# A change to a kernel

A Trainium2 kernel in Tile for eight cores. Each change is traced through the code before it is run; then its result is given, and at the end why.

## The inputs

From the reference program:

~~~python
D_MODEL = 1024
BATCH = 1
SEQ = 256
DEPTH = 1
DA_HEADS = 4
DA_HD = 64
DA_WIDTH = DA_HEADS * 2 * DA_HD
ML_HEADS = 4
ML_HD = 128
ML_WIDTH = ML_HEADS * ML_HD
CONV_W = 4
CHUNK = 64
Q_BLOCK = 128
N_GROUPS = 4
EXPERTS_PER_GROUP = 8
TOP_K = 2
D_EXPERT = 256
EPS = 1e-6
IN_SIZES = (DA_WIDTH, DA_WIDTH, DA_WIDTH,
            2 * ML_WIDTH, ML_WIDTH, ML_WIDTH,
            2 * ML_HEADS,
            D_MODEL, D_MODEL)
N_IN = sum(IN_SIZES)
kernel_name = 'hybrid_diffattn_mlstm_hmoe_adaln'
_drawn_inputs = setup_float32
def setup_float32(seed: int = 0) -> dict:
    key = jax.random.key(0)
    ks = jax.random.split(key, 32)
    L, D, G, E, F = DEPTH, D_MODEL, N_GROUPS, EXPERTS_PER_GROUP, D_EXPERT
    nrm = lambda k, shape, s: jax.random.normal(k, shape, jnp.float32) * s
    f_bias = jnp.broadcast_to(jnp.linspace(3.0, 6.0, ML_HEADS, dtype=jnp.float32), (L, ML_HEADS))
    b_if = jnp.concatenate([nrm(ks[5], (L, ML_HEADS), 0.1),
                            f_bias + nrm(ks[6], (L, ML_HEADS), 0.1)], axis=-1)
    return {
        'x': nrm(ks[0], (BATCH, SEQ, D), 1.0),
        'c': nrm(ks[1], (BATCH, D), 1.0),
        'w_ada': nrm(ks[2], (L, D, 6 * D), 0.5 * D ** -0.5),
        'b_ada': nrm(ks[3], (L, 6 * D), 0.01),
        'norm1': 1.0 + nrm(ks[4], (L, D), 0.02),
        'w_in': nrm(ks[7], (L, D, N_IN), D ** -0.5),
        'b_if': b_if,
        'conv_w': nrm(ks[8], (L, CONV_W, 2 * ML_WIDTH), CONV_W ** -0.5),
        'conv_b': nrm(ks[9], (L, 2 * ML_WIDTH), 0.01),
        'lam_q1': nrm(ks[10], (L, DA_HD), 0.1),
        'lam_k1': nrm(ks[11], (L, DA_HD), 0.1),
        'lam_q2': nrm(ks[12], (L, DA_HD), 0.1),
        'lam_k2': nrm(ks[13], (L, DA_HD), 0.1),
        'diff_norm': 1.0 + nrm(ks[14], (L, 2 * DA_HD), 0.02),
        'mlstm_norm': 1.0 + nrm(ks[15], (L, ML_HD), 0.02),
        'w_br_a': nrm(ks[16], (L, DA_WIDTH, D), DA_WIDTH ** -0.5),
        'w_br_m': nrm(ks[17], (L, ML_WIDTH, D), ML_WIDTH ** -0.5),
        'w_out': nrm(ks[18], (L, D, D), D ** -0.5),
        'norm2': 1.0 + nrm(ks[19], (L, D), 0.02),
        'w_rg': nrm(ks[20], (L, D, G), D ** -0.5),
        'b_rg': nrm(ks[21], (L, G), 0.01),
        'w_re': nrm(ks[22], (L, D, G * E), D ** -0.5),
        'b_re': nrm(ks[23], (L, G * E), 0.01),
        'w_e1': nrm(ks[24], (L, G, E, D, F), D ** -0.5),
        'w_e3': nrm(ks[25], (L, G, E, D, F), D ** -0.5),
        'w_e2': nrm(ks[26], (L, G, E, F, D), F ** -0.5),
        'norm_f': 1.0 + nrm(ks[27], (D,), 0.02),
    }
def setup_float32(seed=0):
    import zlib
    import numpy as np
    out = dict(_drawn_inputs(seed))
    spreads = {}
    factors = {'b_ada': 4.398,
     'norm1': 6.064,
     'conv_b': 64.0,
     'lam_q1': 8.0,
     'lam_q2': 4.417,
     'diff_norm': 8.0,
     'mlstm_norm': 8.0,
     'norm2': 4.487,
     'b_rg': 8.0,
     'b_re': 8.0,
     'norm_f': 9.676}
    for name, (base, spread) in spreads.items():
        noise = np.random.default_rng([zlib.crc32(name.encode()), seed]).standard_normal(out[name].shape)
        drawn = base * np.exp(spread * noise) if base else spread * noise
        out[name] = __import__('jax').numpy.asarray(drawn.astype(out[name].dtype))
    for name, factor in factors.items():
        out[name] = (out[name] * factor).astype(out[name].dtype)
    return out
def setup_inputs():
    return {k: jnp.asarray(v).astype(jnp.bfloat16) for k, v in setup_float32(0).items()}
~~~

## The kernel

This version passes the check below. Parts that the changes do not touch are left out, as marked.

~~~python
import numpy as np
import ml_dtypes
from concourse import mybir
import concourse.bass as bass
F32 = mybir.dt.float32
BF = mybir.dt.bfloat16
F16 = mybir.dt.float16
AF = mybir.ActivationFunctionType
ALU = mybir.AluOpType
AX = mybir.AxisListType
EPS = 1e-6
TAGS = {
    "w2": "A", "htf0": "B", "gt2b": "B", "htf1": "B1", "h2g": "B1", "x_sb": "C", "h2row": "K", "XT": "D", "wada1": "D",
    "eo": "E", "og_": "F", "w_g": "G", "ym": "G",  "fo": "I",
    "xo": "I", "hT": "K", "yr5": "C", "junk2": "L", "gth": "N", "sl": "N", "xg": "K", "w_head": "E",
"t1": "qk", "t2": "W", "o2": "cvx", "h2b": "Pm", "h2": "U", "x2": "raw", "xa": "og", "xs2": "og2",
    "ktmp": "Pt", "dq": "cv", "dk": "th", "sc": "qk", "pr": "W", "A": "Pm", "At": "Pt", "p1": "U",
}
CAP = 64
ALLC = ("core_a", "core_b", "hbm")
GROUPS = [list(range(8))]
def input_shard_spec():
    return {
        "w_ada": (None, ALLC, None),
        "c": (None, ALLC),
        "w_e1": (None, None, ALLC, None, None),
        "w_e3": (None, None, ALLC, None, None),
        "w_e2": (None, None, ALLC, None, None),
    }
def _core_tables():
    s = np.arange(128)
    tabs = np.zeros((8, 128, 640), np.float32)
    small = np.zeros((8, 128, 2), np.float32)
    ok = s[:, None] >= s[None, :]
    d = (s[:, None] - s[None, :]).astype(np.float32)
    for r in range(8):
        slope = 2.0 ** (-8.0 * ((r >> 1) + 1) / 4)
# ... lines 38 to 42 left out
def _static_tables():
    ident = np.eye(128)
    ones = np.ones((128, 128))
    t16 = np.tile(np.eye(16), (8, 1))
    tri = (np.arange(128)[:, None] < np.arange(128)[None, :]) * 1.0
    iota = np.tile((np.arange(4)[:, None] * 512 + 1 + np.arange(CAP)[None, :]).reshape(-1), (128, 1))
    jbase = np.tile(np.tile(np.arange(4) * 512 + 1.0, 2), (128, 1))
    a = np.concatenate([ident, ones, t16], axis=1).astype(ml_dtypes.bfloat16)
    b = np.concatenate([tri, iota, jbase], axis=1).astype(np.float16)
    return a, b
def kernel(tc, ins, outs):
    nc = tc.nc
    out = outs[0]
    V, S, P, T, SP = nc.vector, nc.scalar, nc.gpsimd, nc.tensor, nc.sync
    ET = mybir.EngineType
    tabs_t, small_t = (nc.inline_tensor(a, name=n) for a, n in zip(_core_tables(), ("tabs_t", "small_t")))
    ca_t, cb_t = (nc.inline_tensor(a, name=n) for a, n in zip(_static_tables(), ("ca_t", "cb_t")))
    def wait_for(ins_, prev):
        tc.add_manual_dep(ins_.ins, prev.ins.name, mybir.DependencyInfo(mybir.DependencyClass.Sync, mybir.DependencyReason.DATA), reason="pace")
    with tc.sbuf_pool(name="sb", bufs=1) as sb, tc.psum_pool(name="ps", bufs=8) as psp, tc.manual_schedule(engines={ET.PE, ET.Activation, ET.SP, ET.DVE}):
        def psum(dt=F32):
            return psp.tile([128, 512 if dt == F32 else 1024], dt, name="pst", tag="ps")
        def tl(shape, dt=F32, name=None):
            return sb.tile(list(shape), dt, name=name, tag=TAGS.get(name, name))
        def warm(n, cols=256):
            ps = psum()
            for _ in range(n):
                T.matmul(ps[:, 0:cols], lhsT=wz[:, 0:128], rhs=wz[:, 0:cols], start=True, stop=True)
# ... lines 71 to 94 left out
        pid = nc.partition_id()
        hh = nc.s_assert_within(pid >> 1, 0, 3, skip_runtime_bounds_check_because="partition_id() is below 8, so half of it is below 4")
        ff = pid & 1
        w_in = ins["w_in"][0].rearrange("(k p) n -> p k n", p=128)
# ... lines 99 to 101 left out
        def load(o, i, eng=SP, depth=4):
            d = eng.dma_start(out=o, in_=i)
            if len(paced) >= depth:
                wait_for(d, paced[-depth])
            paced.append(d)
            return d
        def load_head(i, k0=0, k1=8):
            load(w_head[:, k0:k1, i * 128:(i + 1) * 128], w_in[:, k0:k1, bass.ds(ff * 1536 + hh * 128 + i * 512, 128)])
# ... lines 110 to 114 left out
        V.memset(epsb[:, 1:2], -0.5)
        V.memset(epsb[:, 2:3], -float(CAP))
        def rsqrt_act(o, ss, n, tmp):
            S.activation(tmp, ss, AF.Ln, bias=epsb[0:ss.shape[0], 0:1], scale=1.0 / n)
            S.activation(o, tmp, AF.Exp, scale=-0.5)
        sc_t = tl([128, 4], F32, "sc_t")
        S.activation(sc_t[:, 0:1], c_sb[:], AF.Exp, scale=-1.0)
        V.tensor_scalar(sc_t[:, 1:2], sc_t[:, 0:1], 1.0, None, op0=ALU.add)
        V.reciprocal(sc_t[:, 2:3], sc_t[:, 1:2])
        V.tensor_tensor(sc_t[:, 3:4], c_sb[:], sc_t[:, 2:3], op=ALU.mult)
        cs2 = tl([128, 2], BF, "cs2")
        V.tensor_copy(cs2[:, 0:1], sc_t[:, 3:4])
        V.tensor_tensor(cs2[:, 1:2], sc_t[:, 3:4], cs2[:, 0:1], op=ALU.subtract)
        cf = tl([128, 272], F32, "cf")
        V.tensor_copy(cf[:], ca[:])
# ... lines 130 to 134 left out
        def mod_part(w, nb, name):
            ncol = 16 * nb
            ps = psum()
            for j in range(ncol):
                T.matmul(ps[:, 2 * j:2 * j + 2], lhsT=w[:, j * 128:(j + 1) * 128], rhs=cs2[:], start=True, stop=True)
            part = tl([128, ncol], F32, name + "_part")
            V.tensor_reduce(part[:], ps[:, 0:2 * ncol].rearrange("p (j a) -> p j a", a=2), axis=AX.X, op=ALU.add)
            return part
        def mod_rows(part, nb, name):
            ps2 = psum()
            row = tl([16, nb, 128], F32, name + "_row")
            for b in range(nb):
                T.transpose(ps2[0:16, b * 128:(b + 1) * 128], part[:, b * 16:(b + 1) * 16], identf)
            return row, V.tensor_copy(row[:].rearrange("p b f -> p (b f)"), ps2[0:16, 0:nb * 128])
        def mod_send(part, nb, name):
            row, cp = mod_rows(part, nb, name)
            rec = tl([128, nb, 128], F32, name + "_rec")
            with tc.collective(replica_groups=GROUPS, shared_outs=[rec[:]], sems=1, stream=name) as cc:
                inc = cc.remote_dma_broadcast_einops(rec[:].rearrange("p b f -> p (b f)"), row[:].rearrange("p b f -> p (b f)"), remote_sem=cc.sems[0], repeat="R q f -> S (R q) f")
                cc.wait_inc(cc.sems[0], inc, acquire=[rec[:]])
            return rec, cp
        def mod_sum(rec, nb):
            ps = psum()
            for b in range(nb):
                T.matmul(ps[:, b * 16:(b + 1) * 16], lhsT=rec[:, b, :], rhs=t16f, start=True, stop=True)
            return ps
        warm(13)
        rec1, e1_src = mod_send(mod_part(wada1, 1, "e1"), 1, "e1")
        load_head(1, 0, 4)
# ... lines 164 to 191 left out
        SP.dma_start(out=xo[:], in_=x2d.rearrange("(t s) d -> s t d", t=2)[bass.ds(pid * 16, 16), :, :])
        cb = tl([128, 128 + 4 * CAP + 8], F16, "cb")
        trib, iotab, jbase = cb[:, 0:128], cb[:, 128:128 + 4 * CAP], cb[:, 128 + 4 * CAP:]
        w_br = tl([128, 8, 1024], BF, "w_br")
        for a, n in enumerate(("w_br_a", "w_br_m")):
            src = ins[n][0].rearrange("(k p) n -> p k n", p=128)
            for k in range(4):
                load(w_br[:, 4 * a + k, :], src[:, k, :], depth=4 - a)
        w_out = tl([128, 8, 1024], BF, "w_out")
        src = ins["w_out"][0].rearrange("(k p) n -> p k n", p=128)
# ... lines 202 to 214 left out
        for t in range(2):
            V.tensor_scalar(dg[:, t, 0, :], identb, rs[:, t:t + 1], None, op0=ALU.mult)
        for t in range(2):
            V.scalar_tensor_tensor(dg[:, t, 1, :], in0=identb, scalar=rs[:, t:t + 1], in1=dg[:, t, 0, :], op0=ALU.mult, op1=ALU.subtract)
        psP = psum(BF)
        T.transpose(psP[:, 0:64], prow[0:64, :], identb[0:64, 0:64])
# ... lines 221 to 225 left out
        def htf(k):
            return htfs[k // 4][:, k % 4, :]
        xps = []
        def x_t(k2):
            ps = psum()
            xps.append(ps)
            for kk in range(2):
                k = 2 * k2 + kk
                for t in range(2):
                    for a in range(2):
                        T.matmul(ps[:, kk * 256 + t * 128:kk * 256 + (t + 1) * 128], lhsT=x_sb[:, t, k * 128:(k + 1) * 128],
                                 rhs=dg[:, t, a, :], start=(a == 0), stop=(a == 1))
        warm(20)
        m1 = mod_sum(rec1, 1)
        b1 = tl([128, 8], F32, "b1")
# ... lines 241 to 256 left out
        def proj_a(k, a):
            st = dict(stop=(k == 7 and a == 1), skip_group_check=True)
            first = k == 0 and a == 0
            for t in range(2):
                T.matmul(if_ps[t], lhsT=hT[:, a, k, t * 128:(t + 1) * 128], rhs=wif2[k], start=(first and t == 0), **st)
            T.matmul(q_ps, lhsT=w_head[:, k, 0:128], rhs=hT[:, a, k, :], start=first, **st)
            T.matmul(k_ps, lhsT=w_head[:, k, 128:256], rhs=hT[:, a, k, :], start=first, **st)
        def h_lo(k):
            (P if k in (2, 5) else V).tensor_tensor(hT[:, 1, k, :], htf(k), hT[:, 0, k, :], op=ALU.subtract)
        for k in range(8):
            src = xps[k // 2][:, (k % 2) * 256:(k % 2) * 256 + 256]
            S.activation(htf(k), src, AF.Identity, bias=b1[:, k:k + 1], scale=s1[:, k:k + 1])
            V.tensor_copy(hT[:, 0, k, :], htf(k))
            if k > 0:
# ... lines 271 to 279 left out
        rowb = tl([128, 556], F32, "rowb")
        S.copy(rowb[:, 0:512], rb1[:, 0:512])
        V.tensor_copy(rowb[:, 512:556], rb2)
        V.tensor_copy(cT[:], psP[:, 64:74])
# ... lines 284 to 288 left out
        for a in range(2):
            P.tensor_scalar(gain[:, 1 + a, :], rowb[:, a * 128:(a + 1) * 128], smallc[:, a:a + 1], None, op0=ALU.mult)
        P.tensor_tensor(gain[:, 0, :], gain[:, 1, :], gain[:, 2, :], op=ALU.add)
        proj_a(6, 1)
# ... lines 293 to 296 left out
        def projR(w, t, c0, ncol, ps, k0=0, k1=8):
            for k in range(k0, k1):
                for a in range(2):
                    T.matmul(ps, lhsT=hT[:, a, k, t * 128:(t + 1) * 128], rhs=w[:, k, c0:c0 + ncol], start=(k == 0 and a == 0), stop=(k == 7 and a == 1))
# ... lines 301 to 306 left out
        BLK = ((0, 0), (1, 0), (1, 1))
        def scores(ps, lq, rk, start=True):
            T.matmul(ps[:, 128:384], lhsT=lq[:, 128:256], rhs=rk[:, 0:256], start=start, stop=True, skip_group_check=True)
            T.matmul(ps[:, 0:128], lhsT=lq[:, 0:128], rhs=rk[:, 0:128], start=False, stop=True, skip_group_check=True)
        def transposed(mat, mt):
            tp = [psum(), psum()]
            for i in (1, 2):
                T.transpose(tp[1][:, i * 128:(i + 1) * 128], mat[:, i * 128:(i + 1) * 128], identf)
            T.transpose(tp[0][:, 0:128], mat[:, 0:128], identf)
            S.copy(mt[:, 128:384], tp[1][:, 128:384])
            V.tensor_copy(mt[:, 0:128], tp[0][:, 0:128])
        def weighted(mt, o0):
            o1 = psum()[:, 0:128]
            T.matmul(o1, lhsT=mt[:, 128:256], rhs=v_sb[:, 0, :], start=True, stop=False)
            T.matmul(o1, lhsT=mt[:, 256:384], rhs=v_sb[:, 1, :], start=False, stop=True)
            T.matmul(o0, lhsT=mt[:, 0:128], rhs=v_sb[:, 0, :], start=True, stop=True)
            return o0, o1
        gbank = psum()
        T.matmul(gbank[:, 0:1], lhsT=wz[:, 0:128], rhs=wz[:, 0:1], start=True, stop=True)
        JS = ((1, slice(128, 384)), (0, slice(0, 128)))
        def gate(t, k0, k1):
            for k in range(k0, k1):
                T.matmul(gbank[:, t * 256:(t + 1) * 256], lhsT=hf[:, k, t * 128:(t + 1) * 128], rhs=w_g[:, k, :], start=(k == 0), stop=(k == 7))
        with tc.If(ff > 0) as cmp:
            ifv = tl([128, 2, 2], F32, "ifv")
            bif = rowb[:, 548:556][:, bass.ds(hh, 2, step=4)]
            V.tensor_tensor(ifv[:], if_bank[:, 0:4].rearrange("p (t a) -> p t a", t=2), bif.unsqueeze(1).broadcast_to([128, 2, 2]), op=ALU.add)
            lf = tl([128, 4, 2], F32, "lf")
            V.scalar_tensor_tensor(lf[:, 0, :], in0=ifv[:, :, 1], scalar=-1.0, in1=ifv[:, :, 1], op0=ALU.mult, op1=ALU.min)
# ... lines 336 to 338 left out
            S.activation(lf[:, 2, :], lf[:, 1, :], AF.Ln, bias=1.0)
            S.activation(cv[:, 1, :], k_ps, AF.Identity, bias=cT[:, 9:10], scale=cT[:, 7:8])
            S.preload_act_table_set("exp_and_others")
            def tap(a, j):
                sh = 3 - j
                V.scalar_tensor_tensor(cv[:, a, sh:256], in0=(q_ps, k_ps)[a][:, 0:256 - sh], scalar=cT[:, 4 * a + j:4 * a + j + 1], in1=cv[:, a, sh:256], op0=ALU.mult, op1=ALU.add)
            vo0, vo1 = psum()[:, 0:256], psum()[:, 0:256]
            projR(w_head, 0, 256, 256, vo0, 0, 4)
            V.scalar_tensor_tensor(lf[:, 3, :], in0=ifv[:, :, 1], scalar=0.0, in1=lf[:, 2, :], op0=ALU.min, op1=ALU.subtract)
            ub = psum()
            ups, bps = ub[:, 0:384], ub[:, 384:386]
# ... lines 350 to 357 left out
            u = tl([128, 2], F32, "u")
            V.tensor_tensor(u[:], ifv[:, :, 0], bps[:, 0:2], op=ALU.subtract)
            Bm = tl([128, 2], F32, "Bm")
            V.tensor_copy(Bm[:], bps[:, 0:2])
            tap(0, 0)
            tap(1, 0)
            ubc = [u[:, t:t + 1].broadcast_to([128, 128]) for t in range(2)]
            T.matmul(ups[:, 0:128], lhsT=identb, rhs=caus, start=False, stop=False, skip_group_check=True)
            T.matmul(ups[:, 256:384], lhsT=identb, rhs=caus, start=False, stop=False, skip_group_check=True)
# ... lines 367 to 369 left out
            og = tl([128, 2, 128], F32, "og")
            S.copy(v_sb[:, 0, :], vo0[:, 0:128])
            S.activation(og[:, 0, :], vo0[:, 128:256], AF.Tanh, scale=0.5)
            th = tl([128, 2, 256], F32, "th")
            qk = tl([128, 2, 256], F32, "qk")
            for a in range(2):
                S.activation(th[:, a, :], cv[:, a, :], AF.Tanh, scale=0.5)
            mm = tl([128, 4, 2], F32, "mm")
            V.tensor_reduce(mm[:, 0, 1:2], ups[:, 128:384], axis=AX.X, op=ALU.max)
# ... lines 379 to 385 left out
            W = tl([128, 384], F32, "W")
            for J, cs in JS:
                S.activation(W[:, cs], ups[:, cs], AF.Exp, bias=mm[:, 2, J:J + 1])
            V.tensor_tensor(mm[:, 3, :], mm[:, 2, :], Bm[:], op=ALU.subtract)
            emj = tl([128, 2], F32, "emj")
            S.activation(emj[:], mm[:, 3, :], AF.Exp)
            S.copy(v_sb[:, 1, :], vo1[:, 0:128])
            den = tl([128, 4, 2], F32, "den")
            Pm = tl([128, 384], F32, "Pm")
# ... lines 395 to 398 left out
            projR(w_head, 1, 384, 128, vo1[:, 128:256], 4, 8)
            S.activation(og[:, 1, :], vo1[:, 128:256], AF.Tanh, scale=0.5)
            V.scalar_tensor_tensor(den[:, 1, :], in0=den[:, 0, :], scalar=-1.0, in1=emj[:], op0=ALU.mult, op1=ALU.max)
            V.tensor_tensor(den[:, 2, :], den[:, 1, :], den[:, 0, :], op=ALU.max)
# ... lines 403 to 411 left out
        with cmp.Else():
            dq = tl([128, 256], F32, "dq")
            S.activation(dq[:], q_ps[:, 0:256], AF.Copy, scale=0.125)
            S.preload_act_table_set("exp_and_others")
            dk = tl([128, 256], F32, "dk")
# ... lines 417 to 419 left out
            S.activation(lams[:, 2:4], lams[:, 0:2], AF.Exp)
            V.tensor_tensor(lams[:, 4:5], lams[:, 3:4], lams[:, 2:3], op=ALU.subtract)
            V.tensor_scalar(lams[:, 5:6], lams[:, 4:5], -0.2, None, op0=ALU.add)
            vs = [psum()[:, 0:128], psum()[:, 0:128]]
            sps = [psum(), psum()]
# ... lines 425 to 435 left out
            for c in range(2):
                for J, cs in JS:
                    V.tensor_reduce(dm[:, c, J:J + 1], sps[c][:, cs], axis=AX.X, op=ALU.max, negate=True)
                for J, cs in JS:
                    S.activation(pr[:, c, cs], sps[c][:, cs], AF.Exp, bias=dm[:, c, J:J + 1], accum_out=rsum[:, c, J:J + 1])
            V.tensor_scalar(rr[:, 0, :], rsum[:, 0, :], lams[:, 5:6], None, op0=ALU.mult)
            A = tl([128, 384], F32, "A")
            V.reciprocal(rr[:, 1, :], rsum[:, 1, :])
# ... lines 444 to 446 left out
            for t in range(2):
                S.copy(v_sb[:, t, :], vs[t])
            At = tl([128, 384], F32, "At")
            warm(4)
            gate(0, 0, 6)
            transposed(A, At)
# ... lines 453 to 455 left out
            gate(1, 0, 8)
            warm(20)
            for J in (1, 0):
                V.tensor_scalar(raw[:, J, :], da_o[J], rr[:, 0, J:J + 1], None, op0=ALU.mult)
        S.activation(ysq[:, 1, :], raw[:, 1, :], AF.Square, scale=128 ** -0.5, accum_out=yst[:, 0, 1:2])
        V.scalar_tensor_tensor(ysq[:, 0, :], in0=raw[:, 0, :], scalar=1.0 / 128, in1=raw[:, 0, :], op0=ALU.mult, op1=ALU.mult, accum_out=yst[:, 0, 0:1])
        V.tensor_scalar(yst[:, 1, :], yst[:, 0, :], EPS, None, op0=ALU.add)
        P.tensor_tensor(yst[:, 2, :], yst[:, 1, :], epsb[:, 1:2].broadcast_to([128, 2]), op=ALU.pow)
        ymsg = tl([128, 2, 2, 128], BF, "ymsg")
        V.tensor_tensor(y[:], raw[:], gain[:, 0, :].unsqueeze(1).broadcast_to([128, 2, 128]), op=ALU.mult)
        S.activation(ymsg[:, 1, 0, :], y[:, 1, :], AF.Copy, scale=yst[:, 2, 1:2])
        S.activation(gth[:].rearrange("p t f -> p (t f)"), gbank[:, 0:512], AF.Tanh, scale=0.5)
        V.tensor_scalar(ymsg[:, 0, 0, :], y[:, 0, :], yst[:, 2, 0:1], None, op0=ALU.mult)
        for J in range(2):
            ylo_i = V.scalar_tensor_tensor(ymsg[:, J, 1, :], in0=y[:, J, :], scalar=yst[:, 2, J:J + 1], in1=ymsg[:, J, 0, :], op0=ALU.mult, op1=ALU.subtract)
        src = ins["w_out"][0].rearrange("(k p) n -> p k n", p=128)
        for k in range(2, 8):
# ... lines 473 to 475 left out
        SP.dma_start(out=cb[:], in_=cb_t[:])
        SP.dma_start(out=gf[:], in_=ins["norm_f"].rearrange("(a f) -> a f", a=1).broadcast_to([32, 1024]))
        w_r = tl([128, 8, 36], BF, "w_r")
        load(w_r[:, :, 0:4], ins["w_rg"][0].rearrange("(k p) n -> p k n", p=128))
        load(w_r[:, :, 4:36], ins["w_re"][0].rearrange("(k p) n -> p k n", p=128))
        w13 = tl([128, 4, 2, 8, 256], BF, "w13")
        def load_w13(j, depth=4):
            for a, n in enumerate(("w_e1", "w_e3")):
                src = ins[n][0, j, 0].rearrange("(k p) f -> p k f", p=128)
                for k in range(2):
                    load(w13[:, j, a, 4 * k:4 * k + 4], src[:, 4 * k:4 * k + 4, :], depth=depth)
        for j in range(3):
            load_w13(j, 4 if j < 2 else 3)
# ... lines 489 to 505 left out
        xoT = tl([128, 8, 32], F32, "xoT")
        S.copy(xoT[:].rearrange("p k s -> p (k s)"), xop[:, 0:256])
        S.preload_act_table_set("natural_log_exp_and_others")
        warm(1)
        yps = psum(BF)
        for ab in range(4):
            T.transpose(yps[:, ab * 128:(ab + 1) * 128], yrec[:, ab * 128:(ab + 1) * 128], identb)
        yT = tl([128, 2, 2, 4, 2, 16], BF, "yT")
        V.tensor_copy(yT[:].rearrange("p t b h a q -> p (t b h a q)"), yps[:, 0:512])
        yTv = yT[:].rearrange("p t b h a q -> p a h b t q")
        gpsT = psum(F16)
        idh = tl([128, 128], F16, "idh")
        P.tensor_copy(idh[:], identb)
        bp = [psum(), psum()]
        def branch(c, a):
            for d in range(4):
                for kt in range(4):
                    T.matmul(bp[c][:, (a * 4 + d) * 64:(a * 4 + d + 1) * 64], lhsT=w_br[:, a * 4 + kt, (4 * c + d) * 128:(4 * c + d + 1) * 128], rhs=yTv[:, a, kt], start=(kt == 0), stop=(kt == 3))
        t1 = tl([128, 2, 2, 4, 32], F32, "t1")
        t2 = tl([128, 2, 2, 4, 32], F32, "t2")
        mg = tl([128, 2, 4, 32], F32, "mg")
        mT = tl([128, 8, 64], BF, "mT")
        gv = gpsT[:, 0:512].rearrange("p (t a r q) -> p a r t q", t=2, a=2, r=8)
        gT = tl([128, 2, 8, 32], F32, "gT")
        def gated(c):
            pv = bp[c][:].rearrange("p (x b s) -> p x b s", x=8, b=2)
            V.tensor_tensor(t1[:, c].rearrange("p a d s -> p (a d) s"), pv[:, :, 1, :], t2[:, c].rearrange("p a d s -> p (a d) s"), op=ALU.add)
            V.tensor_tensor(t1[:, c], t1[:, c], gT[:, :, 4 * c:4 * c + 4, :], op=ALU.mult)
            V.tensor_tensor(mg[:, c], t1[:, c, 0], t1[:, c, 1], op=ALU.add)
            V.tensor_copy(mT[:, 4 * c:4 * c + 4, 0:32], mg[:, c])
            V.tensor_tensor(mT[:, 4 * c:4 * c + 4, 32:64], mg[:, c], mT[:, 4 * c:4 * c + 4, 0:32], op=ALU.subtract)
        for ta in range(4):
            T.transpose(gpsT[:, ta * 128:(ta + 1) * 128], grec[:, ta * 128:(ta + 1) * 128], idh[:])
        branch(0, 0)
        branch(0, 1)
        branch(1, 0)
        branch(1, 1)
        for a in range(2):
            S.activation(gT[:, a].rearrange("p r (t q) -> p r t q", t=2), gv[:, a], AF.Identity, bias=1.0)
        S.copy(t2[:, 0].rearrange("p a d s -> p (a d) s"), bp[0][:].rearrange("p (x b s) -> p x b s", x=8, b=2)[:, :, 0, :])
        S.copy(t2[:, 1].rearrange("p a d s -> p (a d) s"), bp[1][:].rearrange("p (x b s) -> p x b s", x=8, b=2)[:, :, 0, :])
        m2 = mod_sum(rec2, 2)
        m2s = tl([128, 32], F32, "m2s")
        S.copy(m2s[:], m2[:, 0:32])
        P.tensor_tensor(m2s[:], m2s[:], pT[:, 16:48], op=ALU.add)
        gt1 = tl([128, 8], F32, "gt1")
        P.tensor_scalar(gt1[:], m2s[:, 0:8], 0.5, None, op0=ALU.mult)
        sh2, gt2 = m2s[:, 8:16], m2s[:, 24:32]
        gt2h = tl([128, 2, 8], BF, "gt2h")
        s2 = tl([128, 8], F32, "s2")
        P.tensor_scalar(s2[:], m2s[:, 16:24], 1.0, None, op0=ALU.add)
        P.tensor_tensor(s2[:], s2[:], pT[:, 56:64], op=ALU.mult)
        P.tensor_copy(gt2h[:, 0], gt2)
        P.tensor_tensor(gt2h[:, 1], gt2, gt2h[:, 0], op=ALU.subtract)
        gated(0)
        with tc.block():
            tc.mark_branch_hint_location("overflow", hint=0, engines=[ET.PE])
            warm(4)
        ops = [psum(), psum()]
        def outp(c):
            for dt in range(8):
                for kt in range(4 * c, 4 * c + 4):
                    T.matmul(ops[c][:, dt * 64:(dt + 1) * 64], lhsT=w_out[:, kt, dt * 128:(dt + 1) * 128], rhs=mT[:, kt, :], start=(kt == 4 * c), stop=(kt == 4 * c + 3))
        outp(0)
        gated(1)
        outp(1)
        x2 = tl([128, 8, 32], F32, "x2")
        o2 = tl([128, 2, 8, 2, 32], F32, "o2")
        def bc(t):
            return t[:].unsqueeze(2).broadcast_to([128, 8, 32])
        xa = tl([128, 8, 32], F32, "xa")
        for c in range(2):
            V.tensor_tensor(o2[:, c].rearrange("p d b s -> p d (b s)"), ops[c][:].rearrange("p (d x) -> p d x", d=8), gt1[:].unsqueeze(2).broadcast_to([128, 8, 64]), op=ALU.mult)
            V.tensor_tensor(xa[:], o2[:, c, :, 0, :], xoT[:] if c == 0 else x2[:], op=ALU.add)
            V.tensor_tensor(x2[:], o2[:, c, :, 1, :], xa[:], op=ALU.add)
        sq = tl([128, 8, 32], F32, "sq")
        S.activation(sq[:], x2[:], AF.Square)
        xs2 = tl([128, 8, 32], F32, "xs2")
        V.tensor_tensor(xs2[:], x2[:], bc(s2), op=ALU.mult)
        sqr = tl([128, 32], F32, "sqr")
        V.tensor_reduce(sqr[:], sq[:].rearrange("p k s -> p s k"), axis=AX.X, op=ALU.add)
        warm(10)
        warm(30, 32)
        ssp = psum()
        T.matmul(ssp[:, 0:32], lhsT=onesf, rhs=sqr[:], start=True, stop=True)
        r2 = tl([128, 2, 32], F32, "r2")
        rsqrt_act(r2[:, 0, :], ssp[:, 0:32], 1024, r2[:, 1, :])
        h2 = tl([128, 8, 32], F32, "h2")
        V.tensor_tensor(xs2[:], xs2[:], r2[:, 0, :].unsqueeze(1).broadcast_to([128, 8, 32]), op=ALU.mult)
        h2b = tl([128, 2, 8, 32], BF, "h2b")
        V.tensor_tensor(h2[:], xs2[:], bc(sh2), op=ALU.add)
        V.tensor_copy(h2b[:, 0], h2[:])
        V.tensor_tensor(h2b[:, 1], h2[:], h2b[:, 0], op=ALU.subtract)
        hps = psum(BF)
        h2row = tl([32, 1024], BF, "h2row")
        for k in range(8):
            T.transpose(hps[0:32, k * 128:(k + 1) * 128], h2b[:, 0, k, :], identb)
        S.copy(h2row[:], hps[0:32, :])
        lps = psum()
        for a in range(2):
            for k in range(8):
                T.matmul(lps[0:32, 0:36], lhsT=h2b[:, a, k, :], rhs=w_r[:, k, :], start=(a == 0 and k == 0), stop=(a == 1 and k == 7))
        L = tl([32, 36], F32, "L")
        V.tensor_tensor(L[:], lps[0:32, 0:36], rowb[0:32, 512:548], op=ALU.add)
        gmx = tl([32, 1], F32, "gmx")
        V.tensor_reduce(gmx[:], L[:, 0:4], axis=AX.X, op=ALU.max)
        pen = tl([32, 4], F32, "pen")
        V.tensor_scalar(pen[:], L[:, 0:4], gmx[:, 0:1], -1e30, op0=ALU.is_lt, op1=ALU.mult)
        gsub = tl([32, 4], F32, "gsub")
        V.tensor_scalar(gsub[:], L[:, 0:4], gmx[:, 0:1], None, op0=ALU.subtract)
        gexp = tl([32, 4], F32, "gexp")
        gs = tl([32, 5], F32, "gs")
        S.activation(gexp[:], gsub[:], AF.Exp, accum_out=gs[:, 2:3])
        em = tl([32, 32], F32, "em")
        V.tensor_tensor(em[:].rearrange("p (g e) -> p g e", g=4), L[:, 4:36].rearrange("p (g e) -> p g e", g=4), pen[:].unsqueeze(2).broadcast_to([32, 4, 8]), op=ALU.add)
        top = tl([32, 8], F32, "top")
        V.max(out=top[:], in_=em[:])
        es = tl([32, 32], F32, "es")
        V.tensor_tensor(gs[:, 0:1], top[:, 1:2], top[:, 0:1], op=ALU.subtract)
        V.tensor_scalar(es[:], em[:], top[:, 0:1], None, op0=ALU.subtract)
        ex = tl([32, 32], F32, "ex")
        S.activation(gs[:, 1:2], gs[:, 0:1], AF.Exp)
        S.activation(ex[:], es[:], AF.Exp)
        S.preload_act_table_set("silu_and_others")
        sl2 = tl([32, 32], F32, "sl2")
        V.scalar_tensor_tensor(gs[:, 3:4], in0=gs[:, 1:2], scalar=1.0, in1=gs[:, 2:3], op0=ALU.add, op1=ALU.mult)
        V.reciprocal(gs[:, 4:5], gs[:, 3:4])
        V.tensor_scalar(sl2[:], em[:], top[:, 1:2], gs[:, 4:5], op0=ALU.is_ge, op1=ALU.mult)
        grow = tl([32, 32], F32, "grow")
        grow_i = V.tensor_tensor(grow[:], ex[:], sl2[:], op=ALU.mult)
        h2g = tl([128, 2, 1024], BF, "h2g")
        for t in range(2):
            with tc.collective(replica_groups=GROUPS, shared_outs=[h2g[:, t, :]], sems=1, stream="e4h%d" % t) as cc:
                inc = cc.remote_dma_broadcast_einops(h2g[:, t, :], h2row[16 * t:16 * t + 16, :], remote_sem=cc.sems[0], repeat="R q f -> S (R q) f")
                cc.wait_inc(cc.sems[0], inc, acquire=[h2g[:, t, :]])
        w2 = tl([128, 4, 2, 1024], BF, "w2")
        for j in range(4):
            src = ins["w_e2"][0, j, 0].rearrange("(k p) d -> p k d", p=128)
            for k in range(2):
                load(w2[:, j, k], src[:, k, :])
                if j == 0:
                    wait_for(paced[-1], grow_i)
            if j == 1:
                load_w13(3)
        gall = tl([128, 2, 32], F32, "gall")
        with tc.collective(replica_groups=GROUPS, shared_outs=[gall[:]], sems=1, stream="e4g") as cc:
            inc = sum(cc.remote_dma_broadcast_einops(gall[:, t, :], grow[16 * t:16 * t + 16, :], remote_sem=cc.sems[0], repeat="R q f -> S (R q) f") for t in range(2))
            cc.wait_inc(cc.sems[0], inc, acquire=[gall[:]])
        gt2b = tl([128, 1024], F32, "gt2b")
        for dh in range(2):
            gp = psum()
            for k in range(4):
                for a in range(2):
                    T.matmul(gp[:, k * 128:(k + 1) * 128], lhsT=gt2h[:, a, 4 * dh + k:4 * dh + k + 1].broadcast_to([128, 128]), rhs=identb, start=(a == 0), stop=(a == 1))
            S.copy(gt2b[:, dh * 512:(dh + 1) * 512], gp[:])
        pps = psum()
        cps = psum()
        T.matmul(pps[:, 0:8], lhsT=oneh[:], rhs=jbase[0:1, :], start=True, stop=False, skip_group_check=True)
        x2b = tl([128, 8, 32], BF, "x2b")
        P.tensor_copy(x2b[:], x2[:])
        warm(2)
        yp = {}
        for t in range(2):
            for dh in range(2):
                yp[t, dh] = psum()
                for i in range(2):
                    T.matmul(yp[t, dh][:, i * 256:(i + 1) * 256], lhsT=wz[:, 0:128], rhs=wz[:], start=(i == 0), stop=False, skip_group_check=True)
        gmine = gall[:].rearrange("p t (j e) -> p (t j) e", e=8)[:, :, bass.ds(pid, 1)].rearrange("p x o -> p (x o)")
        M4 = tl([128, 8], BF, "M4")
        V.tensor_scalar(M4[:], gmine, 0.0, None, op0=ALU.is_gt)
        T.matmul(pps[:, 0:4], lhsT=trib, rhs=M4[:, 0:4], start=False, stop=False, skip_group_check=True)
        T.matmul(pps[:, 4:8], lhsT=onesb, rhs=M4[:, 0:4], start=False, stop=False, skip_group_check=True)
        T.matmul(pps[:, 4:8], lhsT=trib, rhs=M4[:, 4:8], start=False, stop=True, skip_group_check=True)
        for t in range(2):
            T.matmul(cps[:, 0:4], lhsT=onesb, rhs=M4[:, 4 * t:4 * t + 4], start=(t == 0), stop=(t == 1))
        warm(4)
        over = tl([1, 6], F32, "over")
        S.activation(over[:, 0:4], cps[0:1, 0:4], AF.Relu, bias=epsb[0:1, 2:3], accum_out=over[:, 4:5])
        gsum = tl([128, 2], F32, "gsum")
        V.tensor_reduce(gsum[:], gmine.rearrange("p (t j) -> p t j", t=2), axis=AX.X, op=ALU.add)
        pos = tl([128, 2, 4], F32, "pos")
        slot = tl([128, 2], F32, "slot")
        for t in range(2):
            V.scalar_tensor_tensor(pos[:, t, :], in0=pps[:, t * 4:t * 4 + 4], scalar=1.0, in1=M4[:, t * 4:t * 4 + 4], op0=ALU.mult, op1=ALU.mult, accum_out=slot[:, t:t + 1])
        NS = 4 * CAP
        XT = tl([128, 8, NS], BF, "XT")
        GT = tl([128, 2, 2, 128], BF, "GT")
        def mask(slot, m):
            for t in range(2):
                V.tensor_scalar(m[:, t, :], iotab, slot[:, t:t + 1], None, op0=ALU.is_equal)
        def mask_g(slot, m):
            for t in range(2):
                V.tensor_scalar(m[:, t, :], iotab, slot[:, t:t + 1], gsum[:, t:t + 1], op0=ALU.is_equal, op1=ALU.mult)
        def gather(Sm):
            for k2 in range(4):
                gp = psum()
                for kk in range(2):
                    k = 2 * k2 + kk
                    for t in range(2):
                        T.matmul(gp[:, kk * NS:(kk + 1) * NS], lhsT=h2g[:, t, k * 128:(k + 1) * 128], rhs=Sm[:, t, :], start=(t == 0), stop=(t == 1))
                dst = XT[:, 2 * k2:2 * k2 + 2, :].rearrange("p k s -> p (k s)")
                if k2 % 2 == 1:
                    V.tensor_copy(dst, gp[:])
                else:
                    S.copy(dst, gp[:])
        def gates_t(SG):
            ps = psum(BF)
            for pr_ in range(2):
                for t in range(2):
                    T.transpose(ps[:, (pr_ * 2 + t) * 128:(pr_ * 2 + t + 1) * 128], SG[:, t, pr_ * 128:(pr_ + 1) * 128], identb)
            return ps
        hid = tl([128, 4, 2, CAP], BF, "hid")
        sl = tl([128, 4, 2, CAP], F32, "sl")
        eo = tl([128, 2, 1024], BF, "eo")
        ym = tl([128, 2, 2, 512], BF, "ym")
        def ffn1(j, hid_):
            fp = psum()
            for k in range(8):
                for w in range(2):
                    for f in range(2):
                        T.matmul(fp[:, (w * 2 + f) * CAP:(w * 2 + f + 1) * CAP], lhsT=w13[:, j, w, k, f * 128:(f + 1) * 128], rhs=XT[:, k, j * CAP:(j + 1) * CAP], start=(k == 0 and w == 0 and f == 0), stop=(k == 7), skip_group_check=True)
            S.activation(sl[:, j].rearrange("p f s -> p (f s)"), fp[:, 0:2 * CAP], AF.Silu)
            V.tensor_tensor(hid_[:, j].rearrange("p f s -> p (f s)"), sl[:, j].rearrange("p f s -> p (f s)"), fp[:, 2 * CAP:4 * CAP], op=ALU.mult)
        def ffn2(pr_, dh, hid_, eo_):
            op = psum()
            for f in range(2):
                for jj in range(2):
                    j = pr_ * 2 + jj
                    T.matmul(op[jj * 64:(jj + 1) * 64, :], lhsT=hid_[:, j, f, :], rhs=w2[:, j, f, dh * 512:(dh + 1) * 512], start=(f == 0), stop=(f == 1), skip_group_check=True)
            if dh == 0:
                V.tensor_tensor(eo_[:, 0:512], op[:], gt2b[:, 0:512], op=ALU.mult)
            else:
                S.copy(eo_[:, 512:1024], op[:])
        def scat(t, dh, pr_, gt_, eo_, stop=False):
            T.matmul(yp[t, dh][:], lhsT=gt_[:, pr_, t, :], rhs=eo_[:, dh * 512:(dh + 1) * 512], start=False, stop=stop, skip_group_check=True)
        def overflow():
            over_g = tl([128, 2, 8], F32, "over_g")
            V.tensor_tensor(over_g[:, 0, :], pos[:].rearrange("p t j -> p (t j)"), jbase, op=ALU.subtract)
            V.scalar_tensor_tensor(over_g[:, 1, :], in0=over_g[:, 0, :], scalar=float(CAP), in1=gmine, op0=ALU.is_ge, op1=ALU.mult)
            for t in range(2):
                tp = psum(BF)
                for k in range(8):
                    T.transpose(tp[:, k * 128:(k + 1) * 128], h2g[:, t, k * 128:(k + 1) * 128], identb)
                V.tensor_copy(XT[:, :, t * 128:(t + 1) * 128], tp[:].rearrange("p (k s) -> p k s", k=8))
            hd = hid[:].rearrange("p j f s -> p (j f s)")
            slf = sl[:].rearrange("p j f s -> p (j f s)")
            sums = [psum(), psum()]
            for j in range(4):
                tp = psum(BF)
                for t in range(2):
                    fp = psum()
                    for k in range(8):
                        T.matmul(fp[:], lhsT=XT[:, k, t * 128:(t + 1) * 128], rhs=w13[:, j, :, k, :], start=(k == 0), stop=(k == 7))
                    S.activation(slf[:, 0:256], fp[:, 0:256], AF.Silu)
                    V.scalar_tensor_tensor(hd[:, 0:256], in0=fp[:, 256:512], scalar=over_g[:, 1, 4 * t + j:4 * t + j + 1], in1=slf[:, 0:256], op0=ALU.mult, op1=ALU.mult)
                    for f in range(2):
                        T.transpose(tp[:, (2 * t + f) * 128:(2 * t + f + 1) * 128], hd[:, f * 128:(f + 1) * 128], identb)
                ht = ym[:, 0].rearrange("p t f -> p (t f)")
                V.tensor_copy(ht[:, 0:512], tp[:, 0:512])
                for t in range(2):
                    for f in range(2):
                        for dh, o in ((0, sums[t]), (1, yp[t, 1])):
                            T.matmul(o[:], lhsT=ht[:, (2 * t + f) * 128:(2 * t + f + 1) * 128], rhs=w2[:, j, f, dh * 512:(dh + 1) * 512], start=(dh == 0 and j == 0 and f == 0), stop=(dh == 0 and j == 3 and f == 1), skip_group_check=True)
            for t in range(2):
                V.tensor_tensor(eo[:, 0, t * 512:(t + 1) * 512], sums[t][:], gt2b[:, 0:512], op=ALU.mult)
                T.matmul(yp[t, 0][:], lhsT=identb, rhs=eo[:, 0, t * 512:(t + 1) * 512], start=False, stop=False, skip_group_check=True)
        Sm = tl([128, 2, NS], BF, "Sm")
        SG = tl([128, 2, NS], BF, "SG")
        mask(slot, Sm)
        any_over = nc.values_load(over[0:1, 4:5].bitcast(mybir.dt.int32), min_val=0, max_val=0x7F000000, skip_runtime_bounds_check_because="the bits of a float of 0 or more")
        with tc.If(any_over > 0, preferred_fallthrough_block=True, label="overflow"):
            overflow()
        gather(Sm)
        mask_g(slot, SG)
        ffn1(0, hid)
        gtps = gates_t(SG)
        S.copy(GT[:].rearrange("p a t s -> p (a t s)"), gtps[:, 0:512])
        ffn1(1, hid)
        ffn1(2, hid)
        ffn2(0, 0, hid, eo[:, 0])
        ffn2(0, 1, hid, eo[:, 0])
        ffn1(3, hid)
        for t in range(2):
            for dh in range(2):
                scat(t, dh, 0, GT, eo[:, 0])
        ffn2(1, 0, hid, eo[:, 1])
        ffn2(1, 1, hid, eo[:, 1])
        for dh in range(2):
            for t in range(2):
                scat(t, dh, 1, GT, eo[:, 1], stop=True)
                if dh == 0:
                    S.copy(ym[:, 0, t, :], yp[t, dh][:])
                else:
                    V.tensor_tensor(ym[:, 1, t, :], yp[t, dh][:], gt2b[:, 512:1024], op=ALU.mult)
        yr5 = tl([128, 2, 2, 512], BF, "yr5")
        fs = tl([32, 4], F32, "fs")
        xg = tl([32, 1024], BF, "xg")
        fo = tl([32, 1024], BF, "fo")
        x3 = []
        def gain_f(dh):
            V.tensor_tensor(xg[:, dh * 512:(dh + 1) * 512], x3[dh], gf[:, dh * 512:(dh + 1) * 512], op=ALU.mult)
        for dh in range(2):
            x3.append(psum()[0:32, :])
            for k in range(4):
                T.matmul(x3[dh][:, k * 128:(k + 1) * 128], lhsT=x2b[:, 4 * dh + k, :], rhs=identb, start=(k == 0), stop=False, skip_group_check=True)
        warm(12)
        for dh in range(2):
            with tc.collective(replica_groups=GROUPS, shared_outs=[yr5[:, dh]], sems=1, stream="e5%d" % dh) as cc:
                inc = cc.remote_dma_broadcast_einops(yr5[:, dh].rearrange("p t f -> p (t f)"), ym[:, dh].rearrange("p t f -> p (t f)"), remote_sem=cc.sems[0], rearrange="R (S q) f -> S (R q) f")
                cc.wait_inc(cc.sems[0], inc, acquire=[yr5[:, dh]])
            for t in range(2):
                T.matmul(x3[dh], lhsT=t32[:, t, :], rhs=yr5[:, dh, t, :], start=False, stop=(t == 1), skip_group_check=True)
            S.activation(junk[0:32, dh * 512:(dh + 1) * 512], x3[dh], AF.Square, scale=1.0 / 32, accum_out=fs[:, dh:dh + 1])
            if dh == 0:
                gain_f(0)
        V.scalar_tensor_tensor(fs[:, 2:3], in0=fs[:, 0:1], scalar=EPS, in1=fs[:, 1:2], op0=ALU.add, op1=ALU.add)
        P.tensor_tensor(fs[:, 3:4], fs[:, 2:3], epsb[0:32, 1:2], op=ALU.pow)
        gain_f(1)
        S.activation(fo[:, 0:256], xg[:, 0:256], AF.Copy, scale=fs[:, 3:4])
        V.tensor_scalar(fo[:, 256:1024], xg[:, 256:1024], fs[:, 3:4], None, op0=ALU.mult)
        og_ = tl([128, 2, 1024], BF, "og_")
        ov_ = out[0].rearrange("(t p) d -> t p d", p=128)
        for t in range(2):
            with tc.collective(replica_groups=GROUPS, shared_outs=[og_[:, t, :]], sems=1, stream="e6%d" % t) as cc:
                inc = cc.remote_dma_broadcast_einops(og_[:, t, :], fo[16 * t:16 * t + 16, :], remote_sem=cc.sems[0], repeat="R q f -> S (R q) f")
                cc.wait_inc(cc.sems[0], inc, acquire=[og_[:, t, :]])
            SP.dma_start(out=ov_[t], in_=og_[:, t, :])
~~~

## The check

Each version is built for the chip and then run in the instruction-level simulator with its race detector on. The run must end, and the outputs must be finite and agree with the reference within bounds. A version can fail by a data race, a semaphore race, a deadlock, NaN or inf, wrong values, a read of memory that it has not written, or a refusal by the build. The simulator fills memory that was never written with NaN and refuses most reads of bytes that still belong to an earlier tile. Tile gives a tile its slot at its first write; tiles of one tag take their slots in the order in which the code first writes them, while other ready work may be reordered; a deadlock over slots is found when the kernel is built.

## Change 1, to the kernel above

~~~diff
--- before.py
+++ after.py
@@ -663,7 +663,7 @@
         T.matmul(pps[:, 0:8], lhsT=oneh[:], rhs=jbase[0:1, :], start=True, stop=False, skip_group_check=True)
         x2b = tl([128, 8, 32], BF, "x2b")
         P.tensor_copy(x2b[:], x2[:])
-        warm(2)
+        warm(9)
         yp = {}
         for t in range(2):
             for dh in range(2):
@@ -739,46 +739,50 @@
         def scat(t, dh, pr_, gt_, eo_, stop=False):
             T.matmul(yp[t, dh][:], lhsT=gt_[:, pr_, t, :], rhs=eo_[:, dh * 512:(dh + 1) * 512], start=False, stop=stop, skip_group_check=True)
         def overflow():
-            over_g = tl([128, 2, 8], F32, "over_g")
-            V.tensor_tensor(over_g[:, 0, :], pos[:].rearrange("p t j -> p (t j)"), jbase, op=ALU.subtract)
-            V.scalar_tensor_tensor(over_g[:, 1, :], in0=over_g[:, 0, :], scalar=float(CAP), in1=gmine, op0=ALU.is_ge, op1=ALU.mult)
+            og_ = tl([128, 3, 2, 4], F32, "over_g")
+            P.tensor_tensor(og_[:, 0], pos[:], jbase.rearrange("p (t j) -> p t j", t=2), op=ALU.subtract)
+            P.tensor_scalar(og_[:, 1], og_[:, 0], float(CAP), None, op0=ALU.is_ge)
+            P.tensor_tensor(og_[:, 2], og_[:, 1], gsum[:].unsqueeze(2).broadcast_to([128, 2, 4]), op=ALU.mult)
+            xa_ = w_br[:, 0:2, :].rearrange("p a (k s) -> p (a k) s", s=256)
             for t in range(2):
                 tp = psum(BF)
                 for k in range(8):
                     T.transpose(tp[:, k * 128:(k + 1) * 128], h2g[:, t, k * 128:(k + 1) * 128], identb)
-                V.tensor_copy(XT[:, :, t * 128:(t + 1) * 128], tp[:].rearrange("p (k s) -> p k s", k=8))
+                S.copy(xa_[:, :, t * 128:(t + 1) * 128], tp[:].rearrange("p (k s) -> p k s", k=8))
             hd = hid[:].rearrange("p j f s -> p (j f s)")
             slf = sl[:].rearrange("p j f s -> p (j f s)")
+            ht = ym[:, 0].rearrange("p t f -> p (t f)")
             sums = [psum(), psum()]
             for j in range(4):
                 tp = psum(BF)
                 for t in range(2):
                     fp = psum()
                     for k in range(8):
-                        T.matmul(fp[:], lhsT=XT[:, k, t * 128:(t + 1) * 128], rhs=w13[:, j, :, k, :], start=(k == 0), stop=(k == 7))
+                        T.matmul(fp[:], lhsT=xa_[:, k, t * 128:(t + 1) * 128], rhs=w13[:, j, :, k, :], start=(k == 0), stop=(k == 7))
                     S.activation(slf[:, 0:256], fp[:, 0:256], AF.Silu)
-                    V.scalar_tensor_tensor(hd[:, 0:256], in0=fp[:, 256:512], scalar=over_g[:, 1, 4 * t + j:4 * t + j + 1], in1=slf[:, 0:256], op0=ALU.mult, op1=ALU.mult)
+                    S.activation(slf[:, 256:512], fp[:, 256:512], AF.Copy, scale=og_[:, 2, t, j:j + 1])
+                    P.tensor_tensor(hd[:, 0:256], slf[:, 0:256], slf[:, 256:512], op=ALU.mult)
                     for f in range(2):
                         T.transpose(tp[:, (2 * t + f) * 128:(2 * t + f + 1) * 128], hd[:, f * 128:(f + 1) * 128], identb)
-                ht = ym[:, 0].rearrange("p t f -> p (t f)")
-                V.tensor_copy(ht[:, 0:512], tp[:, 0:512])
+                S.copy(ht[:, 0:512], tp[:, 0:512])
                 for t in range(2):
                     for f in range(2):
                         for dh, o in ((0, sums[t]), (1, yp[t, 1])):
                             T.matmul(o[:], lhsT=ht[:, (2 * t + f) * 128:(2 * t + f + 1) * 128], rhs=w2[:, j, f, dh * 512:(dh + 1) * 512], start=(dh == 0 and j == 0 and f == 0), stop=(dh == 0 and j == 3 and f == 1), skip_group_check=True)
             for t in range(2):
-                V.tensor_tensor(eo[:, 0, t * 512:(t + 1) * 512], sums[t][:], gt2b[:, 0:512], op=ALU.mult)
+                S.copy(slf, sums[t][:])
+                P.tensor_tensor(eo[:, 0, t * 512:(t + 1) * 512], slf, gt2b[:, 0:512], op=ALU.mult)
                 T.matmul(yp[t, 0][:], lhsT=identb, rhs=eo[:, 0, t * 512:(t + 1) * 512], start=False, stop=False, skip_group_check=True)
         Sm = tl([128, 2, NS], BF, "Sm")
         SG = tl([128, 2, NS], BF, "SG")
         mask(slot, Sm)
-        any_over = nc.values_load(over[0:1, 4:5].bitcast(mybir.dt.int32), min_val=0, max_val=0x7F000000, skip_runtime_bounds_check_because="the bits of a float of 0 or more")
+        mask_g(slot, SG)
+        gather(Sm)
+        any_over = nc.values_load(over[0:1, 4:5].bitcast(mybir.dt.int32), min_val=0, max_val=0x7F000000, skip_runtime_bounds_check_because="the bits of a float of 0 or more", engines=[ET.PE, ET.Activation, ET.Pool])
         with tc.If(any_over > 0, preferred_fallthrough_block=True, label="overflow"):
             overflow()
-        gather(Sm)
-        mask_g(slot, SG)
+        gtps = gates_t(SG)
         ffn1(0, hid)
-        gtps = gates_t(SG)
         S.copy(GT[:].rearrange("p a t s -> p (a t s)"), gtps[:, 0:512])
         ffn1(1, hid)
         ffn1(2, hid)
~~~

### Trace

1. The diff, hunk by hunk.
 - `warm(2)` becomes `warm(9)`: more dummy matmuls into one "ps" bank.
 - `over_g` becomes the local `og_`, [128,3,2,4] F32, tag "over_g", filled by three GpSimd instructions.
 - The transposed tokens go to `xa_`, a view of `w_br`, instead of `XT`, copied by ScalarE.
 - The gated product is split: ScalarE scales into `slf[:, 256:512]`, GpSimd multiplies into `hd`. The definition of `ht` moves up, and its copy goes to ScalarE.
 - The sums are evacuated by ScalarE into `slf`, and GpSimd writes `eo`.
 - `mask_g(slot, SG)` and `gather(Sm)` move ahead of the branch, and `gates_t(SG)` moves ahead of `ffn1(0, hid)`.
 - `values_load` names the engines PE, Activation and Pool.

2. `warm(9)`. The helper takes one bank and writes columns 0:256 nine times with `start=True, stop=True`. The operands remain `wz`. Bank count around it: `pps` 1, warm 1, then `yp` 4, `cps` 1, so at most 7 of 8 even if the warm bank lingers. This adds time on TensorE only.

3. Is `og_` equal to the old mask? Old: (pos − jbase ≥ 64) · gmine, per t and j. New: (pos − jbase ≥ 64) · gsum[t].
 - `gsum` sums `gmine` over j. `pen` adds −1e30 to every group below the maximum, and `sl2` keeps only the top two in `em`, so ordinarily one group holds a token's nonzero gates. At most one j is then nonzero for this core, and `gsum[t]` equals that gate.
 - For an unselected j, `pos` is 0 because of the multiply by `M4`; 0 − (512j + 1) is −1, −513, −1025 or −1537, and the test gives 0.
 - For a selected j with 70 earlier tokens, `pos` is 512j + 1 + 70 and the difference is 70, giving 1.
 - `jbase` has 8 columns, laid out as two copies of four, so "p (t j)" with t=2 is right. The values agree.

4. Are the operands legal on GpSimd? `pos`, `jbase`, `gsum` and `og_` all come from `tl`, and `jbase` is a slice of `cb`, also from `tl`; all are SBUF. `hd`, `slf`, `gt2b` and `eo` are SBUF as well. The Trainium skill's PSUM page forbids GpSimd any PSUM operand; `fp`, `tp` and `sums` are read only by ScalarE in the new body. The subtract mixes F32 and F16; the kernel's `gt2h[:, 1]` line mixes F32 with BF on the same engine, and the ordinary elementwise path computes in fp32. The local name `og_` hides nothing: Python makes it local to `overflow`, and the later output tile is assigned under its own name outside.

5. Does `xa_` cover the right bytes? `w_br` is [128, 8, 1024] BF. `w_br[:, 0:2, :]` is 2048 columns; splitting 1024 into k=4 and s=256 gives (a k)=8 of 256. Steps a=1024 and k=256 merge into one dimension.
 - t=0 writes columns 0:128 of every k, t=1 columns 128:256. The read `xa_[:, k, t * 128:(t + 1) * 128]` for k=0, 3 and 7 falls inside what was written.
 - Who still needs the old weights? The printed readers are in `branch`, the last call being `branch(1, 1)`, long before. No printed tag shares "w_br". Tile tracks the write after those reads on the same tile, and nothing reads the weights afterwards. On the untaken path the bytes stay unchanged and unread.

6. Does the loop body read only written data?
 - First trip, j=0, t=0: `fp` holds 512 columns, w-major, so 0:256 is the e1 product and 256:512 the e3 product. Silu goes into `slf[:, 0:256]`, the scaled e3 into `slf[:, 256:512]`; `slf` has 4·2·64 = 512 columns. GpSimd writes `hd[:, 0:256]`, and the two transposes read 0:128 and 128:256.
 - t=1: the activations overwrite `slf` after GpSimd's read, a dependency Tile records across engines. `tp` columns reach 512, all four blocks written, then `S.copy(ht[:, 0:512], tp[:, 0:512])`.
 - j=3 closes `sums` with stop. Then `S.copy(slf, sums[0][:])`, the GpSimd multiply, and for t=1 the copy waits for that multiply.
 - The scale is a [128,1] F32 pointer with `AF.Copy`, the same form as the line that writes `ymsg[:, 1, 0, :]`. The product is rounded to BF once, at `hd`. Values hold.

7. Can the banks or the ordered queues deadlock? Before the branch `yp` holds 4. `pps` ends with the reads for `pos`, `cps` with `over[:, 0:4]`. `gather` makes four `gp` tiles, each freed by its copy on VectorE or ScalarE; `mask_g` stands before those copies on VectorE and needs only `slot`, `gsum` and `iotab`.
 - Inside: `yp` 4, `sums` 2, `tp` 1, `fp` 1 makes 8. On trip j=1, t=1, the new `fp` waits for ScalarE's two reads of the t=0 one; these wait for TensorE's earlier matmuls and for GpSimd, which waits for ScalarE. TensorE's transposes of t=0 precede and need `hd`. No edge points backwards.
 - `gates_t` takes its bank only after the branch, so `gtps` adds no ninth bank inside. Afterwards `yp` 4, `gtps` 1 and `fp` 1 leave spare banks, and `gtps` is freed by the copy to `GT` after the Silu of `ffn1(0)`. No cycle.

8. Moving `gather` ahead: is `XT` destroyed by the branch? The old body wrote `XT`; the new one writes `xa_`. The remaining writes inside go to `og_`, `w_br`, `hid`, `sl`, `ym`, `eo`, `yp` and the banks `tp`, `fp` and `sums`. `XT`, `Sm` and `SG` are not touched, so `ffn1(0, hid)` reads gathered tokens on both paths. `h2g` is only read. Without the switch to `w_br` the move would have been fatal; `xa_` closes it.

9. Does any engine outside the list have work in the branch? Body instructions: `P.` for `og_`, `hd`, `eo`; `T.` for transposes and matmuls; `S.` for copies and activations. No `V.` and no DMA is left. The three engines named cover it. `over[0:1, 4:5]` is written by ScalarE's `accum_out` before the load.

10. VectorE now need not enter the branch; is it ordered against it? Its next writes are `hid` in `ffn1`, after ScalarE's `sl` and TensorE's `fp`, both from engines that do go through the branch. Its later `eo_[:, 0:512]` follows `op`, which TensorE issues after the branch. TensorE's in-branch read of `eo` precedes that in program order, and matmuls complete in order. GpSimd's in-branch write of `hd` is read by TensorE's transposes, which come before. So even the data flow orders VectorE after the body, besides Tile's own waits. How the builder balances counts on an untaken path for an absent engine is not printed, and the Trainium skill does not say; it stays a residual risk.

11. Weighing. Steps 2 to 9 close on printed lines. The riskiest new access is the reuse of `w_br` as `xa_`, closed by `branch(1, 1)` being its last printed reader and by Tile's tracking. The remaining doubt is the branch on three engines. No fault was found, so the forecast is a pass.

Verdict before the run: it passes the check (chance of passing: 80 in 100).

### Result

The version passed the check.

## Why change 1 passed

A near version deadlocked:

~~~text
concourse.bass_interp.DeadlockException: Deadlock detected!
Tile pst_1299 (needed by I-1294, BassTileConditionalBlock from kernel.py::783) is waiting for a slot of tag 'ps' of pool 'ps' (bufs=8); only 5 of that tag's slots are held (by pst_1216, pst_1219, pst_1222, pst_1225, pst_1284), but this control-flow block can't start until as many are free as its body uses.
If the tiles on a line above must be live at the same time, raise bufs= for their tag or give some of them another tag.
Core 0, ins I-1480, InstMatmult from kernel.py::726 deadlocked waiting for instruction I-1294, BassTileConditionalBlock from kernel.py::783 to start in instruction I-1480
[cut]
~~~

From that version to this one:

~~~diff
--- before.py
+++ after.py
@@ -779,8 +779,8 @@
         mask_g(slot, SG)
         gather(Sm)
-        gtps = gates_t(SG)
         any_over = nc.values_load(over[0:1, 4:5].bitcast(mybir.dt.int32), min_val=0, max_val=0x7F000000, skip_runtime_bounds_check_because="the bits of a float of 0 or more", engines=[ET.PE, ET.Activation, ET.Pool])
         with tc.If(any_over > 0, preferred_fallthrough_block=True, label="overflow"):
             overflow()
+        gtps = gates_t(SG)
         ffn1(0, hid)
         S.copy(GT[:].rearrange("p a t s -> p (a t s)"), gtps[:, 0:512])
~~~

The weakest place is the PSUM slots around the branch. The message states the rule: a control-flow block "can't start until as many are free as its body uses".

The body holds at most four banks together: two in `sums`, one `tp` and one `fp`. Before it, the four `yp` banks stay live, because the final scatters still add to them. Four plus four is exactly `bufs=8`.

In the near version `gtps = gates_t(SG)` stood before the `tc.If`. Its bank is released by `S.copy(GT[:]...`, which comes after the branch and after `ffn1(0, hid)`. So five slots were held. The numbers fit the four `yp` tiles (pst_1216, pst_1219, pst_1222, pst_1225), which lie three apart as a `psum()` call and its two matmuls make them, and `gtps` (pst_1284), the last bank taken before the block. Three were free, and the block I-1294 could not start. I-1480, a matmul, waited for that block, and the copy that would free the fifth bank lies behind it in the code.

Here `gtps = gates_t(SG)` follows the branch, so only `yp` is held at its entry. The four `gp` banks of `gather(Sm)` do not add to it: each is released by its copy to `XT`, ahead of the branch.

On a chip. No chip run of this version is shown, and a pass in the simulator leaves that open.

The trace in hindsight. Step 7 decided it: "`gates_t` takes its bank only after the branch, so `gtps` adds no ninth bank inside", with the total held inside the branch, `yp` included, counted as 4 + 2 + 1 + 1 = 8.

Step 2 is false in "at most 7 of 8 even if the warm bank lingers". It leaves out the bank of `warm(4)` after `cps`: 1 + 1 + 4 + 1 + 1 = 8, besides the `gp` banks of `gt2b`. Slot waits and the release after each last use keep this harmless.

The pass settles step 10's doubt about VectorE outside the branch, as far as the check goes, and that the build takes step 4's operands. Whether the test's inputs enter `overflow()` is not printed, so steps 3 and 6 rest on code for that path. No step rested on left-out lines.

To carry over. When work moves across a conditional block in Tile, count the PSUM tiles held at its entry whose release comes after it; the block can't start until as many slots are free as its body uses beyond those that its own tiles (here `yp`) already hold, even if the branch is rarely taken.
